# A change to a kernel

A Trainium2 kernel in Tile. Each change is traced through the code before it is run; then its result is given, and at the end why.

## The inputs

From the reference program:

~~~python
D_MODEL = 1024
BATCH = 1
SEQ = 512
DEPTH = 1
HEAD_DIM = 64
BLK = 128
RMS_EPS = 1e-6
NSA_HEADS = 8
NSA_KV_GROUPS = 2
NSA_CMP_LEN = 32
NSA_CMP_STRIDE = 16
NSA_CMP_HIDDEN = 256
NSA_SLC_LEN = 64
NSA_N_SEL = 16
NSA_WINDOW = 512
DIL_CONFIGS = ((128, 1), (512, 4), (2048, 16))
DIL_HEADS_PER_GROUP = 4
DIL_HEADS = DIL_HEADS_PER_GROUP * len(DIL_CONFIGS)
D_FF = ((8 * D_MODEL // 3 + 127) // 128) * 128
Q_NSA = NSA_HEADS * HEAD_DIM
KV_NSA = NSA_KV_GROUPS * HEAD_DIM
GATE_NSA = NSA_HEADS * 3
QKV_DIL = DIL_HEADS * HEAD_DIM
IN_DIM = Q_NSA + 6 * KV_NSA + GATE_NSA + 3 * QKV_DIL + 2 * D_MODEL
DIL_OUT = DIL_HEADS_PER_GROUP * HEAD_DIM
kernel_name = "hybrid_nsa_dilated_macaron_block"
_drawn_inputs = setup_inputs
def setup_inputs(seed: int = 0) -> dict:
    key = jax.random.key(seed)
    ks = iter(jax.random.split(key, 32))
    def w(shape, fan_in):
        return jax.random.normal(next(ks), (DEPTH,) + shape, jnp.float32) * fan_in ** -0.5
    def gain():
        return 1.0 + 0.01 * jax.random.normal(next(ks), (DEPTH, D_MODEL), jnp.float32)
    inp = {}
    inp["x"] = jax.random.normal(next(ks), (BATCH, SEQ, D_MODEL), jnp.float32)
    inp["ffn1_pre"] = gain()
    inp["ffn1_post"] = gain()
    inp["ffn1_w_gate"] = w((D_MODEL, D_FF), D_MODEL)
    inp["ffn1_w_up"] = w((D_MODEL, D_FF), D_MODEL)
    inp["ffn1_w_down"] = w((D_FF, D_MODEL), D_FF)
    inp["mix_pre"] = gain()
    inp["mix_post"] = gain()
    inp["w_in"] = w((D_MODEL, IN_DIM), D_MODEL)
    inp["nsa_pe_k"] = 0.1 * jax.random.normal(next(ks), (DEPTH, NSA_CMP_LEN, HEAD_DIM), jnp.float32)
    inp["nsa_w_ck1"] = w((NSA_CMP_LEN * HEAD_DIM, NSA_CMP_HIDDEN), NSA_CMP_LEN * HEAD_DIM)
    inp["nsa_w_ck2"] = w((NSA_CMP_HIDDEN, HEAD_DIM), NSA_CMP_HIDDEN)
    inp["nsa_pe_v"] = 0.1 * jax.random.normal(next(ks), (DEPTH, NSA_CMP_LEN, HEAD_DIM), jnp.float32)
    inp["nsa_w_cv1"] = w((NSA_CMP_LEN * HEAD_DIM, NSA_CMP_HIDDEN), NSA_CMP_LEN * HEAD_DIM)
    inp["nsa_w_cv2"] = w((NSA_CMP_HIDDEN, HEAD_DIM), NSA_CMP_HIDDEN)
    inp["w_nsa_o"] = w((Q_NSA, D_MODEL), Q_NSA)
    inp["w_dil_o"] = w((DIL_OUT, D_MODEL), DIL_OUT)
    inp["w_mix_out"] = w((D_MODEL, D_MODEL), D_MODEL)
    inp["ffn2_pre"] = gain()
    inp["ffn2_post"] = gain()
    inp["ffn2_w_gate"] = w((D_MODEL, D_FF), D_MODEL)
    inp["ffn2_w_up"] = w((D_MODEL, D_FF), D_MODEL)
    inp["ffn2_w_down"] = w((D_FF, D_MODEL), D_FF)
    return inp
def setup_inputs(seed=0):
    import zlib
    import numpy as np
    out = dict(_drawn_inputs(seed))
    spreads = {}
    factors = {'ffn1_pre': 6.258,
     'ffn1_post': 8.0,
     'mix_pre': 5.249,
     'mix_post': 47.695,
     'nsa_pe_k': 8.0,
     'ffn2_pre': 64.0,
     'ffn2_post': 64.0,
     'nsa_pe_v': 8.0}
    for name, (base, spread) in spreads.items():
        noise = np.random.default_rng([zlib.crc32(name.encode()), seed]).standard_normal(out[name].shape)
        drawn = base * np.exp(spread * noise) if base else spread * noise
        out[name] = __import__('jax').numpy.asarray(drawn.astype(out[name].dtype))
    for name, factor in factors.items():
        out[name] = (out[name] * factor).astype(out[name].dtype)
    return out
~~~

## The kernel

This version passes the check below. Parts that the changes do not touch are left out, as marked.

~~~python
from contextlib import ExitStack
import concourse.bass as bass
import concourse.tile as tile
from concourse import mybir
from concourse.masks import make_identity
F32 = mybir.dt.float32
F32R = mybir.dt.float32r
BF16 = mybir.dt.bfloat16
I32 = mybir.dt.int32
AF = mybir.ActivationFunctionType
OP = mybir.AluOpType
AX = mybir.AxisListType
# ... lines 13 to 54 left out
SPLIT_TAGS = dict(X=["Q"] * 4 + ["KA"] * 2, O=["V"] * 4 + ["KA"] * 2 + ["KB"] * 4 + ["PT"] * 8 + ["W"] * 2 + ["CB", "ring"],
                  Y=["Q"] * 4 + ["KA"] * 2 + ["SP"] * 6)
# ... lines 57 to 60 left out
class Layer:
    def __init__(self, ctx, tc, a):
        self.tc, self.nc, self.a = tc, tc.nc, a
        self.pool = ctx.enter_context(tc.tile_pool(name="sb", bufs=1))
        self.psum = ctx.enter_context(tc.tile_pool(name="ps", bufs=1, space=PSUM))
# ... lines 66 to 71 left out
        for tag, shape, bufs in (("mhalf", [P, 1], 1), ("mark", [P, 1], 1), ("gcol", [P, KT], 1), ("ssum", [P, NT], 1)):
# ... lines 73 to 88 left out
    def slot(self, tag, dt=F32, shape=(P, S)):
# ... lines 90 to 110 left out
        r = self.pool.tile([P] + list(shape), F32, name="raw", tag="raw", bufs=3)
# ... lines 112 to 138 left out
        hi, lo = self.wpair(shape)
# ... lines 140 to 182 left out
    def new_xT(self, shift):
        self.xht, self.xlt = self.x_pair(shift)
        self.xh = [self.xht[:, k] for k in range(KT)]
        self.xl = [self.xlt[:, k] for k in range(KT)]
    def squares(self, t):
        return [self.meansq(x, S) for x in self.x[2 * t:2 * t + 2]]
    def norm_steps(self, t, pre, tags):
# ... lines 190 to 192 left out
        xh, xl = self.xht, self.xlt
# ... lines 194 to 260 left out
    def ring_of(self, gu, wd, td, tiles, loaded):
        NP = NF // 2
        self.order = [((h, p, f), gu[h, p, f]) for p in range(NP) for f in range(2) for h in range(2)][loaded:]
        for name, w in (("B11", wd[0, 0]), ("T2", td[0]), ("T3", td[3]), ("T1", td[2]), ("B21", wd[1, 0]), ("B22", wd[1, 1]),
                        ("T4", td[1])):
# ... lines 266 to 284 left out
        return self.pool.tile([P] + list(shape), F32, name="raw", tag="raw", bufs=3)
    def ffn(self, gu, wd, td, post, finish, xsrc, aside=None, opened=None):
        nc = self.nc
        NP = NF // 2
# ... lines 289 to 294 left out
        def entry(src, slots=False):
# ... lines 296 to 304 left out
        def mms(w, h, n, b, lo=0, hi=S):
# ... lines 306 to 309 left out
        def weight_sums(p):
            put = nc.gpsimd.dma_start
            add = lambda dst, src: put(dst, src, accum_op=OP.add)
            part = lambda q, e, h: wd[e, h, :, q]
            new, one, two = p < NP, 0 <= p - 1 < NP, 0 <= p - 2
            if new:
                chains[p] = r = [self.slot("PT") for _ in range(2)]
                for e in range(2):
                    put(r[e], part(p, e, 1))
            if one:
                add(chains[p - 1][0], part(p - 1, 1, 1))
            if two:
                add(chains[p - 2][0], part(p - 2, 1, 0))
            if new:
                add(r[1], part(p, 0, 1))
                add(r[0], part(p, 0, 0))
# ... lines 326 to 329 left out
            if new:
# ... lines 331 to 341 left out
        def sums(p, ev, od):
# ... lines 343 to 348 left out
            with self.tc.issue_after(self.last_refill):
# ... lines 350 to 363 left out
        def sums_behind(src, n):
            mark = self.sbt("mark", [P, 1])
            behind = nc.gpsimd.tensor_copy(mark, src).ins
            with self.tc.issue_after(behind):
# ... lines 368 to 398 left out
        for p in range(PLAIN):
            acts = []
            for f in range(2):
                key = 2 * p + f
                if p:
                    ws = [None if (key, 0) in banks and h == 0 else entered(p, h, f) for h in range(2)]
                    bs = [banks[key, n] if (key, n) in banks else self.bank() for n in range(2)]
                    if f and not opened:
                        with self.tc.issue_after(self.last_sub):
# ... lines 408 to 418 left out
            if p == 0 and not opened:
                tops, t4, rest = self.token_sums(t_tags)
                tops["T4"] = [t4]
            split_even(p)
        t4 = tops["T4"]
        for m in range(len(t4)):
            n = 4 // len(t4)
            c = slice(m * n, m * n + n), slice(256, 512)
            self.split(self.xht[:, c[0], c[1]], self.xlt[:, c[0], c[1]], t4[m])
        tops.update(T4=self.xop(0, 256), B11=self.xop(0, 0), B21=self.xop(4, 0), B22=self.xop(4, 256))
# ... lines 429 to 434 left out
        def prep(p, name):
# ... lines 436 to 440 left out
            elif name == "P6":
# ... lines 442 to 446 left out
            elif name == "P5":
                src = st["s"][0]
            elif name == "P7":
# ... lines 450 to 456 left out
            if name == "P6":
                nc.vector.tensor_sub(blk(p, 0, 1), blk(p, 0, 0), blk(p, 0, 1))
                self.refill(blk(p, 0, 0))
            elif name in ("P7", "P4", "P3"):
                self.refill(src)
        def run(p, name):
            st = state[p]
            w = st.pop(name)
            bank, top = dict(P1="XB11", P2="YB21", P6="XT2", P5="ZT1", P7="XT3", P4="XT4", P3="ZB22")[name][0:1], \
                dict(P1="B11", P2="B21", P6="T2", P5="T1", P7="T3", P4="T4", P3="B22")[name]
            start = name in ("P1", "P2", "P5")
            if start:
                st[bank] = self.bank()
            with self.tc.issue_after(self.last_mm):
# ... lines 471 to 474 left out
        def finished(i, p, name):
            st = state[p]
            t0, t1 = slice(0, 256), slice(256, 512)
            if name in ("P1", "P6", "P7"):
# ... lines 479 to 481 left out
            if name in ("P2", "P7") and "od" not in st:
                st["ev"] = self.slot(LATER_TAGS[0][p - later] if p >= later else "ring")
                st["od"] = self.slot("W")
            if name == "P2":
                v = st["P1c"]
                nc.vector.tensor_add(v, st["Y"], v)
                swiglu(st["ev"][:, t0], v[:, t0], v[:, t1], t0)
            elif name == "P7":
                nc.vector.tensor_add(v, st["Z"], v)
                swiglu(st["od"][:, t1], v[:, t0], v[:, t1], t1)
            elif name == "P4":
                b = st["X"]
                swiglu(st["od"][:, t0], b[:, t0], b[:, t1], t0)
            elif name == "P3":
                v = st["P6c"]
                nc.vector.tensor_add(v, st["Z"], v)
                swiglu(st["ev"][:, t1], v[:, t0], v[:, t1], t1)
# ... lines 499 to 502 left out
        for p in range(PLAIN, NP):
            if p + 1 < NP:
                todo += [(p, n) for n in ("P2", "P6", "P5", "P7")] + [(p + 1, "P1"), (p, "P4"), (p, "P3")]
            else:
                todo += [(p, n) for n in ("P6", "P5", "P7", "P2", "P4", "P3")]
        done, first = 0, {}
        late = []
        def do_late(i):
            while late and late[0][0] <= i:
                with self.tc.issue_after(self.last_sub):
                    late.pop(0)[1]()
        for i, (p, name) in enumerate(todo):
            while done < len(todo) and done <= i + AHEAD:
                with self.tc.issue_after(self.last_sub) if done else ExitStack():
# ... lines 517 to 520 left out
            if p == NP - 1 and name in ("P4", "P3"):
                k0 = 2 * len(first)
                r = self.blocks_of.pop(("B11", k0))
                with self.tc.issue_after(self.last_sub):
# ... lines 525 to 539 left out
    def token_sums(self, tags):
        nc = self.nc
        out = {}
        lo, hi = slice(0, 256), slice(256, 512)
        def diff(dst, a, b):
            part = lambda v, k: v[:, k[0]:k[0] + 4, k[1]].bitcast(F32)
            if isinstance(b, tuple):
                t = self.sbt("tmp", [P, 4, 256], bufs=2)
                nc.vector.tensor_sub(t, part(self.xlt, a), part(self.xlt, b))
                nc.vector.tensor_sub(dst, part(self.xht, a), part(self.xht, b))
            else:
                t = part(self.xlt, a)
                nc.vector.tensor_sub(dst, part(self.xht, a), b)
            nc.vector.tensor_add(dst, dst, t)
        def keep(name, t):
            out[name] = self.keep_sum(tags, [t[:, 0:2], t[:, 2:4]])
        new = lambda: self.sbt("tmp", [P, 4, 256], bufs=2)
        t3 = new()
        diff(t3, (4, hi), (0, hi))
        keep("T3", t3)
        t1 = new()
        diff(t1, (0, hi), (0, lo))
        keep("T1", t1)
        t2 = new()
        diff(t2, (4, hi), t1)
        keep("T2", t2)
        return out, t2, lambda: diff(t2, (4, lo), t2)
    def scaled_sums(self, tags, xt, g, out):
        nc = self.nc
        lo, hi = slice(0, 256), slice(256, 512)
        new = lambda: [self.slot("V").rearrange("p (j c) -> p j c", j=2) for _ in range(2)]
        def diff(k, c, b):
            t = new()
# ... lines 573 to 576 left out
        def less(a, b):
            t = new()
            for j in range(4):
                nc.vector.tensor_sub(t[j // 2][:, j % 2], a(j), b(j))
            return t
        of = lambda t: lambda j: t[j // 2][:, j % 2]
        t1 = less(lambda j: xt[j][:, hi], lambda j: xt[j][:, lo])
        yield
        t3 = diff(4, hi, lambda j: xt[j][:, hi])
        yield
        out["T1"] = self.keep_sum(tags, t1)
        out["T3"] = self.keep_sum(tags, t3)
        yield
        t2 = diff(4, hi, of(t1))
        yield
        out["T2"] = self.keep_sum(tags, t2)
        out["T4"] = diff(4, lo, of(t2))
        yield
    def ffn_down(self, first, E, later, kept, wd, td, post, finish, xsrc, aside, opened):
        nc = self.nc
        NP = NF // 2
# ... lines 598 to 626 left out
        def product(a, wname, banks, start, stop, side=None, tail=0, keep=None, between=None, ahead=None):
# ... lines 628 to 631 left out
            for k0 in range(0, NP, 2):
# ... lines 633 to 635 left out
                if keep and k0 + m > NP - tail:
                    for j in range(m):
                        w = [self.slot(keep.pop(0), F32R) for _ in range(2)]
# ... lines 639 to 649 left out
                if ahead:
                    with self.tc.issue_after(self.last_sub):
# ... lines 652 to 685 left out
        with self.tc.issue_after(self.last_mm):
# ... lines 687 to 691 left out
        product(half(E, 256), "T2", b, True, True, sides[1])
# ... lines 693 to 695 left out
        product(half(parts["X"], 256), "T3", c, True, False, sides[2])
# ... lines 697 to 752 left out
        product(half(parts["O"], 256), "T4", c, False, True, settle, 6, list(HOLD_TAGS), between)
# ... lines 754 to 759 left out
        r = self.pool.tile([P, KT, src.shape[2]], F32, name="raw", tag="raw", bufs=3)
# ... lines 761 to 765 left out
    def proj_T(self, src, bank=None, part=None, w=None):
# ... lines 767 to 770 left out
        c = slice(*(part or (0, S)))
# ... lines 772 to 900 left out
        hi, lo = [v.rearrange("p (c b) -> p c b", b=32)[:, :, 0:NCMP] for v in hs]
        nc.scalar.mul(hi, src, 0.5)
        nc.vector.scalar_tensor_tensor(lo, src, 0.5, hi.bitcast(F32), op0=OP.mult, op1=OP.subtract)
# ... lines 904 to 932 left out
            r = self.pool.tile([P, nk, n], F32, name="raw", tag="raw", bufs=3)
# ... lines 934 to 993 left out
        st = self.sbt("st", [P, 2, NT], bufs=4)
# ... lines 995 to 1006 left out
    def hb_probs(self, st, pt, gate):
        nc = self.nc
        self.gated(st[:, 1], NT, gate)
        for t in (3, 2, 0, 1):
# ... lines 1011 to 1014 left out
            else:
                self.last_pool = nc.gpsimd.tensor_scalar(pp, pp, st[:, 1, t:t + 1], None, op0=OP.mult).ins
# ... lines 1017 to 1040 left out
    def fold(self, dst, half, top, bot):
# ... lines 1042 to 1045 left out
        self.last_fold = nc.vector.tensor_add(dst[rows], near, dst[rows]).ins
    def nsa(self, fillers, sums):
# ... lines 1048 to 1055 left out
        for s, tag in zip(src + src2, "FFSV"):
            w = None
            if tag == "V":
                with self.tc.issue_after(self.scaled[2]), self.tc.issue_after(self.cast_T[1]):
# ... lines 1060 to 1078 left out
        qs, cmps, ws, live = {}, {}, {}, {}
        probs = {}
        for n in range(len(heads) + LAG):
# ... lines 1082 to 1088 left out
            if m >= 0:
                i, half, br = heads[m]
                with self.tc.issue_after(self.unit_mm) if m == 0 else ExitStack():
                    probs[m] = self.hb_probs(*live.pop(m), self.gate[:, :, (i + 4 * half) * 3 + 1 + br])
            if n < len(heads):
                i, half, br = heads[n]
                h = i + 4 * half
                if br == 0:
                    ws[h] = self.slot("W")
                    nc.vector.tensor_scalar(ws[h], self.dm, -(2.0 ** -(h + 1)), None, op0=OP.mult)
                kb, ka = kparts[br]
                live[n] = self.hb_scores(qs[i][half], ka[half], kb, half, ws[h])
            if m >= 0:
                i, half, br = heads[m]
                with self.tc.issue_after(self.last_pool):
                    sums(m)
                if br == 0:
                    out = self.bank("V")
                    if half == 0:
                        of = self.slot("x")
                self.hb_values(probs.pop(m), br, half, out, br == 0)
                if br == 1:
                    nc.tensor.matmul(out, self.vcs[half], cmps[i], start=False, stop=True, skip_group_check=True)
                    self.fold(of, half, out[0:64], out[64:128])
                    if half == 1:
                        self.oh.append(of)
            if n < 2:
                self.hidden(n, gs[n], early)
                if n == 0:
                    early = self.hidden_early(1)
                else:
                    hid = self.gelu()
            if n == 2:
                self.compressed(hid)
                cmps[0] = self.cmp_pair(0, qs[0])
            fillers()
    def table_sums(self, wd, td, b, step):
        put = self.nc.gpsimd.dma_start
        q = slice(b, min(b + 3, NF // 2))
        if step in (0, 1):
            for i, e, h in ((2, 0, 1), (3, 1, 1), (0, 1, 1), (1, 1, 0))[2 * step:2 * step + 2]:
                put(td[i, :, q], wd[e, h, :, q])
        elif step == 2:
            put(td[2, :, q], wd[0, 0, :, q], accum_op=OP.add)
            put(td[3, :, q], wd[0, 1, :, q], accum_op=OP.add)
        elif step == (4 if b == 9 else 5):
            put(td[0, :, q], td[2, :, q], accum_op=OP.add)
        elif step == (6 if b == 9 else 8):
            put(td[1, :, q], td[0, :, q], accum_op=OP.add)
    def merge_unit(self, u):
        if u % 2 == 0:
            self.mraw = self.wcols([(C_GA + u * P, 2 * P)])
        b, _ = self.proj_T(self.mraw[:, :, (u % 2) * P:(u % 2 + 1) * P])
        self.unit_mm = self.last_mm
        s = self.slot("ring")
        self.nc.scalar.copy(s, b)
        self.nc.sync.dma_start(self.gdram[u], s)
    def unit_steps(self, u):
        if u % 2 == 0:
            self.mraw = self.wcols([(C_GA + u * P, 2 * P)])
        w = self.wsplit(self.mraw[:, :, (u % 2) * P:(u % 2 + 1) * P], [KT, P])
        b = self.bank("F")
        for k in range(KT):
            self.mm3(b, w[0][:, k], w[1][:, k], self.xh[k], self.xl[k], k == 0, k == KT - 1)
            if k == KT - 1:
                s = self.slot("ring")
                self.nc.scalar.copy(s, b)
                self.nc.sync.dma_start(self.gdram[u], s)
            if k % 2:
                yield
    def mix_token_sums(self, names):
        nc = self.nc
        lo, hi = slice(0, 256), slice(256, 512)
        part = lambda v, k, c: v[:, k:k + 4, c].bitcast(F32)
        new = lambda: self.wide().rearrange("p (j c) -> p j c", j=4)
        def less(dst, a, t):
            nc.vector.tensor_sub(dst, part(self.xht, *a), t)
            nc.vector.tensor_add(dst, dst, part(self.xlt, *a))
        def keep(name, t):
            self.tops[name] = self.keep_sum(self.top_tags, [t[:, 0:2], t[:, 2:4]])
        if "T1" in names:
            self.top_tags = ["SP"] * 11 + ["V"] * 4 + ["x"]
# ... lines 1171 to 1193 stand in the diff
            r = self.pool.tile([P, 2, 4, 256], F32, name="raw", tag="raw", bufs=3)
            for f in range(2):
                b[h, f] = r[:, f]
                self.nc.sync.dma_start(r[:, f], self.columns((C_GA + (u + 2 * f) * P, 2 * P))[:, 4 * h:4 * h + 4])
        return b
    def unit_blocks(self, u, b):
# ... lines 1200 to 1214 stand in the diff
                            P3=("Y", "B22"))[name]
            start = name in ("P1", "P2", "P5", "P3")
            if start:
                st[key] = self.bank(dict(X="T", Y="V", Z="T")[key])
            for n in range(2):
                c = slice(n * P, (n + 1) * P)
                for j in range(4):
                    self.mm3(st[key][:, n * 256:(n + 1) * 256], hi[:, j, c], lo[:, j, c], self.tops[top][0](j),
                             self.tops[top][1](j), start and n == 0 and j == 0, False, True)
        def store(f, half, v):
            n = u + 2 * f
            nc.sync.dma_start(self.gdram[n:n + 2, :, 256 * half:256 * half + 256].rearrange("n p c -> p n c"),
                              v.rearrange("p (n c) -> p n c", n=2))
        def finish(name):
            if name in ("P1", "P6", "P7", "P4"):
                v = st[name + "c"] = self.slot("ring")
                nc.scalar.copy(v, st["X"])
            for key in dict(P2="Y", P7="Z", P6="Z", P3="Y").get(name, ""):
                v = st[dict(P2="P1c", P7="P7c", P6="P6c", P3="P6c")[name]]
                nc.vector.tensor_add(v, st[key], v)
            if name in ("P2", "P7", "P4", "P3"):
                store(*dict(P2=(0, 0), P7=(1, 1), P4=(1, 0), P3=(0, 1))[name], v)
        for name in ("P1", "P2", "P5", "P6", "P3", "P7", "P4"):
            prep(name)
            run(name)
            finish(name)
            yield
    def dil(self, fillers, early_gates):
        nc = self.nc
        perms = [lambda v: v] + [lambda v: v.rearrange("p (n r) -> p r n", r=4)] * 2
        slopes = [2.0 ** (-8.0 * (n + 1) / 12) for n in range(12)]
        base = self.slot("of")
        base0, base2 = base[:, 0:256], base[:, 256:256 + P]
        nc.gpsimd.affine_select(out=base0, in_=self.dm[:, 256:512], pattern=[[1, 256]], base=0, channel_multiplier=-1,
                                compare_op=OP.is_ge, fill=FILL)
        r4 = self.slot("W", I32)
        nc.gpsimd.iota(r4[:, 0:P], pattern=[[-1, P]], base=P, channel_multiplier=1)
        with self.tc.issue_after(self.last_soft):
            nc.vector.tensor_single_scalar(r4[:, 0:P], r4[:, 0:P], 3, op=OP.bitwise_and)
            nc.vector.tensor_copy(base2, r4[:, 0:P])
            nc.vector.tensor_scalar(base2, base2, 1.0, FILL, op0=OP.min, op1=OP.mult)
            nc.vector.tensor_add(base2, base2, self.dm[:, 384:512])
        stats, probs, raws, bias = [], [], {}, {}
        def project(g, j):
            if j == 0:
                bias[g] = []
                for n in range(2 if g == 0 else 1):
                    w = self.slot("W")
                    width = 256 if g == 0 else P
                    for m in range(S // width):
                        sl = -slopes[4 * g + 2 * n + m] * (1, 4, 4)[g]
                        o = w[:, m * width:(m + 1) * width]
                        nc.vector.tensor_scalar(o, (base0, self.dm[:, 384:512], base2)[g], sl, None, op0=OP.mult)
                        bias[g].append(o)
                stats.append(self.sbt(f"dst{g}", [P, NT, 4, 2]))
                probs.append([])
            b, _ = self.proj_T(raws[g, j][:, :, 0:P])
            q = self.q_parts(b, perms[g])
            b, _ = self.proj_T(raws[g, j][:, :, P:2 * P])
            return (q,) + self.k_parts(b, perms[g])
        def attend(g, j, q, kb, ka):
            st = stats[g]
            for half in range(2):
                hh = 2 * j + half
                w = bias[g][hh]
                rows = {}
                if g == 0:
                    for ts in ((1, 2), (3, 0)):
                        pt = self.slot("PT")
                        b = self.bank("S")
                        blocks = []
                        for n, t in enumerate(ts):
                            lo = max(0, t - 1) * P
                            ncol = (t + 1) * P - lo
                            o = slice(n * 256, n * 256 + ncol)
                            self.scores(b[:, o], q[half], ka[half], kb, half, slice(t * P, (t + 1) * P), slice(lo, lo + ncol))
                            blocks.append((t, ncol, o))
                        for t, ncol, o in blocks:
                            self.softmax_rows(pt[:, o], b[:, o], w[:, 256 - ncol:256], st[:, t, hh, 0:1], st[:, t, hh, 1:2])
                            rows[t] = pt[:, o]
                else:
                    pt = self.slot("x" if (g == 1 and hh < 3) else ("CB" if (g, hh) == (2, 3) else "CP"))
                    b = self.bank("S")
                    for t in range(NT):
                        o = slice(t * P, (t + 1) * P)
                        self.scores(b[:, o], q[half], ka[half], kb, half, o, o)
                    for t in range(NT):
                        o = slice(t * P, (t + 1) * P)
                        self.softmax_rows(pt[:, o], b[:, o], w, st[:, t, hh, 0:1], st[:, t, hh, 1:2])
                        rows[t] = pt[:, o]
                probs[g].append(rows)
            if j == 1 and g:
                nc.sync.dma_start(self.sdram[g - 1].rearrange("(n r) c -> n r c", r=4), st.rearrange("p t h s -> p t (h s)"))
        def load(g, j):
            raws[g, j] = self.wcols([(C_QD + 256 * g + P * j, P), (C_KD + 256 * g + P * j, P)])
        lots = []
        def blocks(n):
            for _ in range(n):
                if next(lots[0], 0) == 0:
                    lots.pop(0)
                    next(lots[0])
        def lot(u):
            lots.append(self.unit_blocks(u, self.unit_loads(u)))
        turns = [(g, j) for g in range(3) for j in range(2)]
        pairs = {}
        load(0, 0)
        load(0, 1)
        for n, t in enumerate(turns):
            pairs[t] = project(*t)
            if n == 0:
                lot(8)
# ... lines 1326 to 1332 stand in the diff
            if n == 1:
                load(1, 1)
            if n == 3:
                load(2, 0)
                lot(12)
                load(2, 1)
        attend(*turns[-1], *pairs.pop(turns[-1]))
        blocks(STEPS[-1])
        nat = [stats[0]]
        for g in range(2):
            n_ = self.sbt(f"nat{g}", [P, NT, 4, 2])
            nc.sync.dma_start(n_.rearrange("p t h s -> p t (h s)"), self.sdram[g].rearrange("(t p) c -> p t c", p=P))
            nat.append(n_)
        mn = self.sbt("mn", [P, NT, 4])
        nc.vector.tensor_tensor(mn, nat[0][:, :, :, 0], nat[1][:, :, :, 0], op=OP.min)
        nc.vector.tensor_tensor(mn, mn, nat[2][:, :, :, 0], op=OP.min)
        fac = [self.sbt(f"fac{g}", [P, NT, 4]) for g in range(3)]
        z = self.sbt("z", [P, NT, 4])
        zt = self.sbt("zt", [P, NT, 4])
        for g in range(3):
            nc.vector.tensor_sub(fac[g], mn, nat[g][:, :, :, 0])
            self.last_exp = nc.scalar.activation(fac[g], fac[g], AF.Exp).ins
            dst_ = z if g == 0 else zt
            nc.vector.scalar_tensor_tensor(dst_, nat[g][:, :, :, 1], 1e-30, fac[g], op0=OP.max, op1=OP.mult)
            if g:
                nc.vector.tensor_add(z, z, zt)
        nc.vector.reciprocal(z, z)
        gf = []
        for g in range(3):
            nc.vector.tensor_mul(fac[g], fac[g], z)
            if g == 0:
                gf.append(fac[0])
            else:
                nc.sync.dma_start(self.fdram[g - 1].rearrange("(t p) c -> p t c", p=P), fac[g])
                f = self.sbt(f"gf{g}", [P, NT, 4])
                nc.sync.dma_start(f, self.fdram[g - 1].rearrange("(n r) c -> n r c", r=4))
                gf.append(f)
        for hh in range(4):
            for g in range(3):
                for t in range(NT):
                    pr = probs[g][hh][t]
                    nc.gpsimd.tensor_scalar(pr, pr, gf[g][:, t, hh:hh + 1], None, op0=OP.mult)
        vt = []
        vtags = ["Q"] * 4 + ["KA"] * 4 + ["V"] * 4
        def keep(b, g, t):
            v = self.slot(vtags[4 * g + t], F32R).rearrange("p (n h d) -> p n h d", n=4, h=2)
            src = b.rearrange("p (n d) -> p n d", n=4)
            copied = nc.scalar.copy(v[:, :, 0], src).ins
            self.kept = copied, nc.vector.tensor_sub(v[:, :, 1], src, v[:, :, 0].bitcast(F32)).ins
            return v
        r = self.wcols([(C_VD, 256)])
        ws = [self.wsplit(r[:, 4 * u:4 * u + 4], [4, 256]) for u in range(2)]
        vt.append([])
        for t in range(NT):
            b = self.bank("FFVS"[t])
            c = slice(t * P, (t + 1) * P)
            for k in range(KT):
                w = ws[k // 4]
                self.mm3(b[:, 0:256], self.xh[k][:, c], self.xl[k][:, c], w[0][:, k % 4], w[1][:, k % 4], k == 0, k == KT - 1)
            vt[0].append(keep(b[:, 0:256], 0, t))
        kept = self.kept
        banks = [self.bank(tag) for tag in "SSTT"]
        wv = self.columns((C_VD + 256, 512))
        for k0 in range(0, KT, 2):
            if k0 % 4 == 0:
                r = self.raw(wv[:, k0:k0 + 4], [4, S])
            w = self.wsplit(r[:, k0 % 4:k0 % 4 + 2], [2, S])
            for j in range(2):
                xs = [x[k0 + j].rearrange("p (n r) -> p r n", r=4) for x in (self.xh, self.xl)]
                for t in range(NT):
                    self.mm3(banks[t], xs[0][:, t], xs[1][:, t], w[0][:, j], w[1][:, j], k0 + j == 0, k0 + j == KT - 1)
        for g in (1, 2):
            vt.append([keep(banks[t][:, 256 * g - 256:256 * g], g, t) for t in range(NT)])
        def value(g, t, hh):
            return vt[g][t][:, hh].rearrange("p h d -> p (h d)")
        def transposed(g, hh):
            pr = probs[g][hh]
            out = []
            if g:
                b = self.bank("T")
# ... lines 1413 to 1455 left out
        for n, of in enumerate(self.oh):
            hi, lo = self.slot("x", F32R), self.slot("SP", F32R)
            with self.tc.issue_after(kept[0]), self.tc.issue_after(kept[1]):
# ... lines 1459 to 1464 left out
        for n in range(len(items) + 1):
# ... lines 1466 to 1468 left out
            with self.tc.issue_after(self.last_value if n == len(items) else self.last_trans):
# ... lines 1470 to 1488 left out
    def mixer(self, post, finish, sums):
# ... lines 1490 to 1512 left out
        def times(d, i, b, behind):
            g = gates[d][i]
            with self.tc.issue_after(behind):
# ... lines 1516 to 1518 left out
            r = self.pool.tile([P, 4, 256], F32, name="raw", tag="raw", bufs=3)
# ... lines 1520 to 1570 left out
        raw = {}
# ... lines 1572 to 1588 left out
        raw = [self.raw_tile([4, S]) for _ in range(2)]
# ... lines 1590 to 1678 left out
    def run(self, out):
# ... lines 1680 to 1682 left out
        NP = NF // 2
# ... lines 1684 to 1748 left out
~~~

## The check

Each version is built for the chip and then run in the instruction-level simulator with its race detector on. The run must end, and the outputs must be finite and agree with the reference within bounds. A version can fail by a data race, a semaphore race, a deadlock, NaN or inf, wrong values, a read of memory that it has not written, or a refusal by the build. The simulator fills memory that was never written with NaN and refuses most reads of bytes that still belong to an earlier tile. Tile gives a tile its slot at its first write; tiles of one tag take their slots in the order in which the code first writes them, while other ready work may be reordered; a deadlock over slots is found when the kernel is built.

## Change 1, to the kernel above

~~~diff
--- before.py
+++ after.py
@@ -1171,23 +1171,24 @@
             self.tops = dict(B11=self.xop(0, 0), B21=self.xop(4, 0), B22=self.xop(4, 256))
             t = self.t1 = new()
             s = new()
-            with self.tc.issue_after(self.last_pool), self.tc.issue_after(self.last_fold):
-                nc.gpsimd.tensor_sub(s, part(self.xlt, 0, hi), part(self.xlt, 0, lo))
+            with self.tc.issue_after(self.last_fold):
+                nc.vector.tensor_sub(s, part(self.xlt, 0, hi), part(self.xlt, 0, lo))
                 nc.vector.tensor_sub(t, part(self.xht, 0, hi), part(self.xht, 0, lo))
                 nc.vector.tensor_add(t, t, s)
             keep("T1", t)
-            return
-        t2 = new()
-        less(t2, (4, hi), self.t1)
-        keep("T2", t2)
-        t3 = new()
-        with self.tc.issue_after(self.last_pool):
-            nc.gpsimd.tensor_sub(t3, part(self.xht, 4, hi), part(self.xht, 0, hi))
-            nc.gpsimd.tensor_add(t3, t3, part(self.xlt, 4, hi))
-            nc.gpsimd.tensor_sub(t3, t3, part(self.xlt, 0, hi))
-        less(t2, (4, lo), t2)
-        keep("T4", t2)
-        keep("T3", t3)
+        if "T2" in names:
+            self.t2 = new()
+            less(self.t2, (4, hi), self.t1)
+            keep("T2", self.t2)
+        if "T3" in names:
+            t, s = new(), new()
+            nc.vector.tensor_sub(t, part(self.xht, 4, hi), part(self.xht, 0, hi))
+            nc.vector.tensor_sub(s, part(self.xlt, 4, hi), part(self.xlt, 0, hi))
+            nc.vector.tensor_add(t, t, s)
+            keep("T3", t)
+        if "T4" in names:
+            less(self.t2, (4, lo), self.t2)
+            keep("T4", self.t2)
     def unit_loads(self, u):
         b = {}
         for h in range(2):
@@ -1200,15 +1201,18 @@
         nc = self.nc
         st = {}
         st["P5"], st["P6"] = [self.sbt("tmp", [P, 4, 256], bufs=2) for _ in range(2)]
-        with self.tc.issue_after(self.last_pool):
-            nc.gpsimd.tensor_add(st["P5"], b[0, 1], b[1, 1])
-            nc.gpsimd.tensor_sub(st["P6"], st["P5"], b[0, 0])
-            nc.gpsimd.tensor_sub(b[0, 1], b[0, 0], b[0, 1])
         def prep(name):
+            with self.tc.issue_after(self.last_fold):
+                if name == "P5":
+                    nc.vector.tensor_add(st["P5"], b[0, 1], b[1, 1])
+                if name == "P6":
+                    nc.vector.tensor_sub(st["P6"], st["P5"], b[0, 0])
+                if name == "P3":
+                    nc.vector.tensor_sub(b[1, 0], b[1, 0], st["P6"])
+                if name == "P7":
+                    nc.vector.tensor_sub(b[0, 1], b[0, 0], b[0, 1])
             src = dict(P1=b[0, 0], P2=b[1, 0], P7=b[0, 1], P4=b[1, 1], P3=b[1, 0]).get(name)
             st["w" + name] = self.wsplit(st[name] if src is None else src, [4, 256])
-            if name == "P6":
-                nc.gpsimd.tensor_sub(b[1, 0], b[1, 0], st["P6"])
         def run(name):
             hi, lo = st["w" + name]
             key, top = dict(P1=("X", "B11"), P2=("Y", "B21"), P6=("X", "T2"), P5=("Z", "T1"), P7=("X", "T3"), P4=("X", "T4"),
@@ -1326,7 +1330,10 @@
                 self.mix_token_sums(("T1",))
             if n == 1:
                 load(1, 0)
-                self.mix_token_sums(("T2", "T3", "T4"))
+            if n == 2:
+                self.mix_token_sums(("T2",))
+                self.mix_token_sums(("T4",))
+                self.mix_token_sums(("T3",))
             if n:
                 attend(*turns[n - 1], *pairs.pop(turns[n - 1]))
                 blocks(STEPS[n - 1])
~~~

### Trace

1. Hunks in order.
 - `mix_token_sums`, T1: the low-part subtraction moves from `nc.gpsimd` to `nc.vector`, and `issue_after(self.last_pool)` goes. It touches `wide()` tiles and `top_tags`.
 - The rest of that function: the early `return` goes and T2, T3 and T4 get their own branches. `t2` becomes `self.t2`, and T3 uses two wide tiles on the Vector engine.
 - `unit_blocks`: the eager gpsimd sums for P5, P6 and P7 move into `prep`, and the later one for P3, already in `prep` under P6, moves under P3; all are now on Vector, behind `last_fold`. They touch the two `tmp` tiles and the raw tiles `b`.
 - `dil`: the T2/T3/T4 call moves from n = 1 to n = 2, in the order T2, T4, T3.

2. T1. `s = xl(0,hi) - xl(0,lo)`, `t = xh(0,hi) - xh(0,lo)`, `t = t + s`. The same values come out as before. `issue_after` adds edges for instructions on the named instruction's engine. `last_fold` is a `nc.vector.tensor_add`, so it covers all three. It is set in `fold`, called from `nsa`. No Pool instruction remains in the block, so the lost `last_pool` edge had nothing left to order. Data dependencies through `s` and `t` are tracked by Tile.

3. Do the branch tests ever select the wrong part? `names` is always a one-element tuple: `("T1",)`, `("T2",)`, `("T4",)`, `("T3",)`. With `("T1",)` execution falls through three false tests, as the `return` did. Each of the others takes one branch. `self.t1` is set at n = 0 and `self.t2` in the T2 call, both before their readers.

4. Values of the three sums.
 - T2: `less` gives xh(4,hi) - t1 + xl(4,hi), unchanged.
 - T4: xh(4,lo) - t2 + xl(4,lo), in place over `self.t2`. `keep("T2", ...)` is traced before that overwrite, so Tile orders the read first.
 - T3: (xh4 - xh0) + (xl4 - xl0) on `hi`, against the old ((xh4 - xh0) + xl4) - xl0. This differs only in fp32 rounding.

5. Do the `top_tags` still fall on the same sums? The list is 11 SP, 4 V, one x, sixteen entries. The old order of `keep` was T1, T2, T4, T3. The new calls give T1, T2, T4, T3 as well. At four each, T3 ends with V, V, V, x in both. The body of `keep_sum` is left out, but its sequence of calls does not change. The x slot matters because `attend` takes `"x"` for g == 1, first reached with `turns[2]` at n = 3. The sums are written at n = 2, still ahead. `attend(0, 0)` at n = 1 uses PT, not SP, V or x, in its printed lines.

6. Operand legality: all moved operations are SBUF to SBUF on full-partition tiles. Inputs start in the same quadrant, so the Trainium skill's hang condition under "VectorE: DVE Perf Modes" has no A instruction here. No PSUM operand is added.

7. `unit_blocks`, run by hand in the order P1, P2, P5, P6, P3, P7, P4.
 - P1 splits b00 and P2 splits b10, both raw.
 - P5 = b01 + b11. b01 is still raw, since its overwrite now belongs to P7.
 - P6 = P5 - b00. P5 has been split but not modified afterwards.
 - P3: b10 = b10 - P6, after P2 read b10.
 - P7: b01 = b00 - b01, after P5 read it.
 - P4 splits b11, unchanged.
 Could `wsplit` destroy its source? It writes to `hi, lo = self.wpair(shape)`; its remaining lines are left out. The old code also read b10 and P6 after splitting them and expected them intact. The new code asks the same of b00 and P5. Nothing printed shows a source being written.

8. `src = dict(...)` is evaluated after the sums and holds views, so the in-place b10 and b01 carry their new contents into `wsplit`. Every read of `st["P5"]` and `st["P6"]` follows its write: P5 at step three, P6 at step four, P3 at step five.

9. Raw slots, three of them. A lot holds two, b[0] and b[1]. Last reads remain P7 for b[0] and P4 for b[1], with the loads in the same trace places. The third slot rotates among `load` tiles as before, so no lifetime gets longer.

10. Does the block reach a top before it exists? At n = 0 only T1 is made. At n = 1, `blocks(STEPS[0])` now runs without T2. P1, P2 and P5 need B11, B21 and T1; P6 needs T2. So `STEPS[0]` must be at most 3, else `self.tops["T2"]` fails at build. `STEPS` is left out. What bounds it: lot(12) is appended after `blocks(STEPS[2])`, and a lot has seven yields. If an eighth step came earlier, `next(lots[0])` on an empty list would fail, so STEPS[0] + STEPS[1] + STEPS[2] is at most 7. An even split gives 2 or 3 first.

11. T3 is first needed by P7, step six, and T4 by P4, step seven. Both are made at n = 2, before `blocks(STEPS[1])`. The only exposed name is therefore T2 at n = 1.

12. Slot lifetimes of the wide tiles. `self.t1` now lives from n = 0 to T2 at n = 2, across one attend, one blocks call and one project. `wide()` is left out, so its tag and count are unseen. Two slots suffice for the sums alone: t1 and s, then t2 replaces s, T2 frees t1, T4 frees t2, and T3's pair takes both. The order T2, T4, T3 is what makes that fit.

13. What if `wide()` shared the two-slot `tmp` tag? With `STEPS[0]` = 2, neither P5 nor P6 is written while t1 is alive, because their first writes now sit in `prep`. With 3, P5 and t1 would fill both slots and t2 would wait on P6, traced after it: a cycle. Both conditions lie in unseen lines, so this is exposure rather than a finding.

14. Within a lot, `tmp` needs two slots: P5 until P6 is computed, P6 until P3. The second lot starts when the first is exhausted, so it finds them releasable.

15. Weighing. The algebra, keep order, engine edges and raw lifetimes all close. The riskiest new access is P7's overwrite of b01 and the late P6 read of P5. It closes by the order `("P1", "P2", "P5", "P6", "P3", "P7", "P4")`. The remaining exposure is the longer hold of t1 against unseen slot counts, which would show as a deadlock at build. The forecast is a pass.

Verdict before the run: it passes the check (chance of passing: 77 in 100).

### Result

The version passed the check. It also gave the right result on a Trainium2 chip.

## Why change 1 passed

A near version deadlocked:

~~~text
DeadlockException: Deadlock detected!
Tile CP_s_6600 (needed by I-6602, InstTensorTensor from kernel.py::1186) is waiting for a slot of tag 'CP' of pool 'sb' (bufs=2); all of that tag's slots are held by CP_s_6588, CP_s_6599.
Tile KB_s_7222 (needed by I-7224, InstMemset from kernel.py::779) is waiting for a slot of tag 'KB' of pool 'sb' (bufs=4); all of that tag's slots are held by KB_s_6824, KB_s_6982, KB_s_6983, KB_s_7221.
Tile raw_7481 (needed by I-7482, InstDMACopy from kernel.py::761) is waiting for a slot of tag 'raw' (without tag= or offset=, a tile's tag is its name) of pool 'sb' (bufs=3); all of that tag's slots are held by raw_6904, raw_6907, raw_6910.
[cut]
~~~

From that version to this one:

~~~diff
--- before.py
+++ after.py
@@ -1333,5 +1333,6 @@
             if n == 2:
                 self.mix_token_sums(("T2",))
-                self.mix_token_sums(("T4", "T3"))
+                self.mix_token_sums(("T4",))
+                self.mix_token_sums(("T3",))
             if n:
                 attend(*turns[n - 1], *pairs.pop(turns[n - 1]))
~~~

The tightest place is the turn n == 2, where the token sums share tag `CP` with two slots. Tag and count come from the message.

In `mix_token_sums` the branch `if "T3" in names:` stands before `if "T4" in names:`. The order of a tuple therefore does not matter, and the near version's `("T4", "T3")` ran T3 first. `self.t2` was still to be read and overwritten by `less(self.t2, (4, lo), self.t2)`, while `t, s = new(), new()` asked for two more tiles. That makes three live tiles for two slots. The message fits: `CP_s_6600` waits while `CP_s_6588` and `CP_s_6599` hold the slots, likely `s`, `self.t2` and `t`. The `KB` and `raw` waits likely follow from the stalled order.

Two separate calls, T4 then T3, make T4's `keep` the last use of `self.t2`. Its slot then frees, and T3's pair takes both. T1's pair also fits, because `s` is dead before T2's tile and `self.t1` is dead after `less(self.t2, (4, hi), self.t1)`. The printed lines of `attend` for g == 0 use `PT`, not `CP`, while `self.t1` waits.

The rule, that a tile needs a free slot at its first write, is Tile's. The order of branches comes from the code.

The trace in hindsight. The forecast was right, and step 12 decided it: "The order T2, T4, T3 is what makes that fit", with two slots, which is what the near version's deadlock shows.

One count is false. Step 12 says t1 lives across "one project"; T1 is made after `project` at n = 0 and read after `project` at n = 2, so two calls lie between.

Left-out lines carried step 10 ("An even split gives 2 or 3 first"), step 5 ("At four each") and the `wsplit` doubt in step 7. The pass settles that T2 exists before P6 needs it, so `STEPS[0]` is at most 3. The message settles step 13's supposition: these tiles are tagged `CP`, not `tmp`.

To carry over. When a helper selects work by membership tests and its scratch tiles share a two-slot tag, follow the order of its branches rather than of the argument, and count the live tiles at each first write, including one kept on `self` between calls.
